# A change to a kernel

A Trainium2 kernel in raw Bass. Each change is traced through the code before it is run; then its result is given, and at the end why.

## The inputs

From the reference program:

~~~python
D_MODEL = 2048
BATCH = 1
SEQ = 256
DEPTH = 2
DEC_BATCH = 8
DEC_SEQ = 8
PAST_LEN = 2048
PAGE_SIZE = 128
N_EVEN = (DEPTH + 1) // 2
N_ODD = DEPTH // 2
EPS = 1e-6
CONV_W = 4
W_LRU = D_MODEL // 2
LRU_BLOCKS = 16
LRU_BS = W_LRU // LRU_BLOCKS
LRU_C = 8.0
H_GLA = 4
DK_GLA = D_MODEL // (4 * H_GLA)
DV_GLA = D_MODEL // (2 * H_GLA)
GLA_RANK = 16
GLA_TAU = 16.0
GLA_CHUNK = 64
_HK = H_GLA * DK_GLA
_HV = H_GLA * DV_GLA
SPLIT0 = (W_LRU, 2 * W_LRU, 2 * W_LRU + _HK, 2 * W_LRU + 2 * _HK, 2 * W_LRU + 2 * _HK + _HV, 2 * W_LRU + 2 * _HK + 2 * _HV)
IN0_COLS = 2 * W_LRU + 2 * _HK + 2 * _HV + GLA_RANK
MIX0 = W_LRU + _HV
M_PROJ = 2
D_INNER = M_PROJ * D_MODEL
H_M = 4
DH_M = D_INNER // H_M
QKV_BS = 4
M_CHUNK = 64
N_GROUPS = 4
E_PER_GROUP = 4
N_EXPERTS = N_GROUPS * E_PER_GROUP
TOP_K_FINE = 2
D_EXPERT = 256
kernel_name = 'hawk_gla_mlstm_hmoe_step'
~~~

The reference program's inputs, by name, type and shape:

~~~text
x_prompt: float32 [1, 256, 2048]
x_sample: float32 [8, 8, 2048]
state_lru_conv: float32 [1, 8, 3, 1024]
state_lru_h: float32 [1, 8, 1024]
state_gla_S: float32 [1, 8, 4, 128, 256]
state_mlstm_conv: float32 [1, 8, 3, 4096]
state_mlstm_C: float32 [1, 8, 4, 1024, 1024]
state_mlstm_n: float32 [1, 8, 4, 1024]
state_mlstm_m: float32 [1, 8, 4]
norm_mix_g: float32 [2, 2048]
norm_ffn_g: float32 [2, 2048]
norm_final_g: float32 [2048]
l0_w_in: float32 [1, 2048, 5136]
l0_lru_conv_w: float32 [1, 4, 1024]
l0_lru_conv_b: float32 [1, 1024]
l0_lru_wa: float32 [1, 16, 64, 64]
l0_lru_ba: float32 [1, 1024]
l0_lru_wx: float32 [1, 16, 64, 64]
l0_lru_bx: float32 [1, 1024]
l0_lru_lam: float32 [1, 1024]
l0_gla_wa2: float32 [1, 16, 512]
l0_gla_ba2: float32 [1, 512]
l0_gla_norm_g: float32 [1, 1024]
l0_w_out: float32 [1, 2048, 2048]
l1_w_up: float32 [1, 2048, 8192]
l1_conv_w: float32 [1, 4, 4096]
l1_conv_b: float32 [1, 4096]
l1_wq: float32 [1, 1024, 4, 4]
l1_wk: float32 [1, 1024, 4, 4]
l1_wv: float32 [1, 1024, 4, 4]
l1_w_ig: float32 [1, 12288, 4]
l1_b_ig: float32 [1, 4]
l1_w_fg: float32 [1, 12288, 4]
l1_b_fg: float32 [1, 4]
l1_skip: float32 [1, 4096]
l1_norm_g: float32 [1, 4096]
l1_w_down: float32 [1, 4096, 2048]
moe_w_rg: float32 [2, 2048, 4]
moe_b_rg: float32 [2, 4]
moe_w_re: float32 [2, 2048, 16]
moe_b_re: float32 [2, 16]
moe_w_gate: float32 [2, 16, 2048, 256]
moe_w_up: float32 [2, 16, 2048, 256]
moe_w_down: float32 [2, 16, 256, 2048]
~~~

## The kernel

This version passes the check below. Parts that the changes do not touch are left out, as marked.

~~~python
from contextlib import ExitStack, contextmanager
import concourse.bass as bass
from concourse import mybir
ALU = mybir.AluOpType
ACT = mybir.ActivationFunctionType
AX_X = mybir.AxisListType.X
F32 = mybir.dt.float32
BF16 = mybir.dt.bfloat16
P = 128
D = 2048
T_P = 256
B = 8
T_S = 8
T = T_P + B * T_S
# ... lines 15 to 17 left out
DC = D // P
W_LRU = 1024
LC = W_LRU // P
# ... lines 21 to 25 left out
XA, GA, QA, KA, VA, GG, AL = 0, 8, 16, 20, 24, 32, 40
DI = 4096
QB = 4
IC = DI // P
DH = DI // H
HC = DH // P
NE, NG, EG = 16, 4, 4
# ... lines 33 to 35 left out
SLOT = 2048
NSLOT = 8
KPS = 4
TPB = 4
# ... lines 40 to 50 left out
PCOL = {}
for _i, _tile in enumerate(PARAM_TILES):
    _at = 0
    for _n, _k in _tile:
        PCOL[_n] = _i * P + _at
        _at += _k
class Signals:
# ... lines 58 to 63 left out
    def take(self):
        if not self.held and self.next > len(self.sems) - self.MOST:
            numbers = [s.num for s in self.sems]
            with self.nc.Block() as block:
                @block.gpsimd
                def _(pool):
                    pool.sem_clear(range(min(numbers), max(numbers) + 1))
# ... lines 71 to 75 left out
def signal(m, name):
    yield m.signals.take()
    m.signals.held -= 1
class Mem:
    def __init__(self, nc, ctx):
        self.signals = Signals(nc)
        def sb(name, shape, dt=F32):
            return ctx.enter_context(nc.sbuf_tensor(name, shape, dt))
        self.x = sb("x_resid", [P, DC, T])
        self.xn = sb("x_norm", [P, DC * T])
        self.ring = sb("ring", [P, NSLOT * SLOT])
        self.arena = sb("arena", [P, 21600])
        self.ident = sb("ident", [P, P])
        self.identb = sb("identb", [P, P], BF16)
        self.ones = sb("ones", [P, P])
        self.causal = sb("causal", [P, P])
# ... lines 92 to 98 stand in the diff
        self.psum = ctx.enter_context(nc.psum_tensor("psum", [P, 8, 512], F32))
        self.XN = self.xn[:, :].rearrange("p (c t) -> p c t", t=T)
def view(buf, at, *shape):
    n = 1
    for s in shape:
        n *= s
    v = buf[:, at:at + n]
# ... lines 106 to 109 left out
def param(m, name, i=0):
    return m.prm[:, PCOL[name] + i:PCOL[name] + i + 1]
def setup(nc, m, I):
    x_tok = view(m.arena, 0, 3, D)
    prow = view(m.arena, 3 * D, len(PARAM_TILES), P)
    with signal(m, "rows_in") as rows_in, signal(m, "consts") as consts, signal(m, "turned") as turned, \
            signal(m, "copied") as copied, nc.Block() as block:
        @block.sync
        def _(sp):
            sp.dma_start(x_tok[:, 0:2, :], I["x_prompt"].rearrange("a (j p) d -> p (a j) d", p=P)).then_inc(rows_in, 16)
            sp.dma_start(x_tok[0:64, 2, :], I["x_sample"].rearrange("b t d -> (b t) d")).then_inc(rows_in, 16)
            for i, tile in enumerate(PARAM_TILES):
                at = 0
                for name, k in tile:
                    src = I[name]
                    letters = " ".join("abcd"[:len(src.shape)])
                    src = src.rearrange(f"{letters} -> ({letters})") if len(src.shape) > 1 else src
                    sp.dma_start(prow[at:at + k, i, :], src.rearrange("(k p) -> k p", p=P)).then_inc(rows_in, 16)
# ... lines 128 to 149 left out
        def _(pe):
# ... lines 151 to 159 left out
            for i, tile in enumerate(PARAM_TILES):
                k = sum(n for _, n in tile)
                pe.wait_ge(copied, DC - 8 + i + 1)
                pe.transpose(m.psum[:, i, 0:k], prow[0:k, i, :], m.ident[0:k, 0:k]).then_inc(turned, 1)
        @block.scalar
        def _(act):
            for c in range(DC):
                act.wait_ge(turned, c + 1)
                act.copy(m.x[:, c, :], m.psum[:, c % 8, 0:T]).then_inc(copied, 1)
            for i, tile in enumerate(PARAM_TILES):
                k = sum(n for _, n in tile)
                act.wait_ge(turned, DC + i + 1)
                act.copy(m.prm[:, i * P:i * P + k], m.psum[:, i, 0:k]).then_inc(copied, 1)
def rmsnorm(nc, m, gain, at, out):
    sq = view(m.ring, 0, 2, T)
    rstd = view(m.ring, 2 * T, T)
    with signal(m, "squared") as squared, signal(m, "summed") as summed, signal(m, "root") as root, \
            nc.Block() as block:
        @block.scalar
        def _(act):
            for c in range(DC):
                if c >= 2:
                    act.wait_ge(summed, c - 1)
                act.activation(sq[:, c % 2, :], m.x[:, c, :], ACT.Square).then_inc(squared, 1)
            act.wait_ge(root, 1)
            act.activation(rstd, rstd, ACT.Sqrt).then_inc(root, 1)
        @block.tensor
        def _(pe):
            for c in range(DC):
                pe.wait_ge(squared, c + 1)
                pe.matmul(m.psum[:, 0, 0:T], m.ones[:, :], sq[:, c % 2, :], start=(c == 0),
                          stop=(c == DC - 1)).then_inc(summed, 1)
        @block.vector
        def _(dve):
            dve.wait_ge(summed, DC)
# ... lines 195 to 201 left out
def linear(nc, m, weights, kc, rhs, copy_to=None, gate=None):
# ... lines 203 to 209 left out
    with ExitStack() as ctx:
# ... lines 211 to 215 left out
        by_act = signals("by_act", cbs)
        by_dve = signals("by_dve", cbs)
        block = ctx.enter_context(nc.Block())
        @block.sync
        def _(sp):
            def load(i, s):
                col = (i * cbs + s // kg) * width
                sp.dma_start(slots[:, s, :, :], w[:, s % kg, :, bass.ds(col, width)]).then_inc(landed[s], 16)
            for s in range(NSLOT):
                load(0, s)
            with sp.Fori(1, passes) as i:
                for s in range(NSLOT):
                    if s % kg < kg - 1:
                        sp.wait_ge(used[s], i)
                    else:
                        sp.wait_ge(tile_done[s // kg], i * TPB)
                    load(i, s)
        @block.tensor
        def _(pe):
            with pe.Fori(0, passes) as i:
                for s in range(NSLOT):
                    cb, g = s // kg, s % kg
                    pe.wait_ge(landed[s], i * 16 + 16)
                    if g == 0:
                        if copy_to is not None:
                            pe.wait_ge(by_act[cb], i * 2 + 2)
                        pe.wait_ge(by_dve[cb], i * TPB + TPB)
                    for k in range(KPS):
                        for t in range(TPB):
                            mm = pe.matmul(m.psum[:, cb * TPB + t, 0:T], slots[:, s, k, t * P:(t + 1) * P],
                                           rhs(g * KPS + k), start=(g == 0 and k == 0),
                                           stop=(g == kg - 1 and k == KPS - 1))
                            if g == kg - 1 and k == KPS - 1:
                                mm.then_inc(tile_done[cb], 1)
# ... lines 250 to 252 left out
        def _(act):
            if copy_to is not None:
                for cb in range(cbs):
                    act.sem_inc(by_act[cb], 2)
                with act.Fori(0, passes) as i:
                    for cb in range(cbs):
                        for t in range(0, TPB, 2):
                            act.wait_ge(tile_done[cb], i * TPB + (t + 1))
                            act.copy(copy_to((i * cbs + cb) * TPB + t),
                                     m.psum[:, cb * TPB + t, 0:T]).then_inc(by_act[cb], 1)
            elif gate is not None:
                with act.Fori(0, passes) as i:
                    for cb in range(cbs):
                        for t in range(TPB):
                            act.wait_ge(tile_done[cb], i * TPB + (t + 1))
                            if t >= 2:
                                act.wait_ge(by_dve[cb], i * TPB + (TPB + t - 1))
                            elif cb:
# ... lines 271 to 278 stand in the diff
                dve.sem_inc(by_dve[cb], TPB)
            with dve.Fori(0, passes) as i:
                for cb in range(cbs):
                    for t in range(TPB):
                        n = (i * cbs + cb) * TPB + t
                        ps = m.psum[:, cb * TPB + t, 0:T]
                        if copy_to is not None:
                            if t % 2:
                                dve.wait_ge(tile_done[cb], i * TPB + (t + 1))
# ... lines 288 to 294 stand in the diff
                            dve.tensor_tensor(x, x, ps, ALU.add).then_inc(by_dve[cb], 1)
def moe(nc, m, I, layer):
    xn = m.XN
    logit = view(m.small, 0, 3, 20)
    rank = view(m.small, 64, 4)
    bias = view(m.small, 72, 20)
    wr = view(m.ring, 0, DC, 20)
# ... lines 302 to 306 left out
    gt16 = view(m.ring, 4096, T)
    gb = view(m.arena, 0, NE, T)
    hid = view(m.arena, NE * T, NE, 2, T)
    ex = view(m.arena, 3 * NE * T, 2, T)
    up = view(m.arena, 3 * NE * T + 2 * T, 2, T)
    with signal(m, "w_in") as w_in, signal(m, "init") as init, signal(m, "logits") as logits, \
            signal(m, "to_exp") as to_exp, signal(m, "expd") as expd, signal(m, "gated") as gated, \
            signal(m, "turned") as turned, signal(m, "gt_done") as gt_done, signal(m, "spread") as spread, \
            signal(m, "kept") as kept, nc.Block() as block:
        @block.sync
        def _(sp):
            sp.dma_start(wr[:, :, 0:NG], I["moe_w_rg"][layer].rearrange("(c p) g -> p c g", p=P)).then_inc(w_in, 16)
            sp.dma_start(wr[:, :, NG:20], I["moe_w_re"][layer].rearrange("(c p) g -> p c g", p=P)).then_inc(w_in, 16)
            sp.dma_start(bias[:, 0:NG], I["moe_b_rg"][layer].partition_broadcast(P)).then_inc(w_in, 16)
            sp.dma_start(bias[:, NG:20], I["moe_b_re"][layer].partition_broadcast(P)).then_inc(w_in, 16)
        @block.gpsimd
        def _(pool):
            for g in range(4):
                pool.memset(rank[:, g:g + 1], float(4 - g))
            pool.memset(logit[:, :, :], 0.0)
            pool.drain().then_inc(init, 1)
        @block.tensor
        def _(pe):
            pe.wait_ge(w_in, 64)
            for j, (t0, n) in enumerate(TILES):
                for c in range(DC):
                    mm = pe.matmul(m.psum[0:n, j, 0:20], xn[:, c, t0:t0 + n], wr[:, c, :], start=(c == 0),
                                   stop=(c == DC - 1))
            mm.then_inc(logits, 1)
            pe.wait_ge(gated, 1)
            for j, (t0, n) in enumerate(TILES):
                mm = pe.transpose(m.psum[0:NE, 3, t0:t0 + n], gates[0:n, j, :, :].rearrange("p g e -> p (g e)"),
# ... lines 339 to 347 left out
        def _(act):
            act.wait_ge(to_exp, 1)
            act.activation(tmp[3], tmp[3], ACT.Exp).then_inc(expd, 1)
            act.wait_ge(to_exp, 2)
            act.activation(tmp[9], tmp[9], ACT.Exp).then_inc(expd, 1)
            for e in range(NE):
                act.wait_ge(spread, e + 1)
                act.copy(gb[:, e, :], m.psum[:, 4 + e % 4, 0:T]).then_inc(kept, 1)
        @block.vector
        def _(dve):
# ... lines 358 to 395 left out
            dve.wait_ge(expd, 2)
# ... lines 397 to 404 left out
            dve.reciprocal(s1, s1)
# ... lines 406 to 412 left out
            dve.tensor_copy(gt16[0:NE, :], m.psum[0:NE, 3, 0:T]).then_inc(gt_done, 1)
    wg = I["moe_w_gate"][layer].rearrange("e (g k p) f -> e p g k f", k=KPS, p=P)
    wu = I["moe_w_up"][layer].rearrange("e (g k p) f -> e p g k f", k=KPS, p=P)
    wd = I["moe_w_down"][layer].rearrange("e (k p) n -> e p k n", p=P)
    slots = view(m.ring, 0, NSLOT, KPS, 512)
    down = view(m.ring, 4 * SLOT, 2, D)
    with ExitStack() as ctx:
        landed = [ctx.enter_context(signal(m, f"gate_up_landed{s}")) for s in range(4)]
        used = [ctx.enter_context(signal(m, f"gate_up_used{s}")) for s in range(3)]
        down_landed = ctx.enter_context(signal(m, "down_landed"))
        hidden_raw = ctx.enter_context(signal(m, "hidden_raw"))
        expd = ctx.enter_context(signal(m, "expd"))
        up_kept = ctx.enter_context(signal(m, "up_kept"))
        hidden = ctx.enter_context(signal(m, "hidden"))
        down_done = ctx.enter_context(signal(m, "down_done"))
        added = ctx.enter_context(signal(m, "added"))
# ... lines 429 to 448 stand in the diff
                for s in range(4):
                    pe.wait_ge(landed[s], e * 32 + 32)
                    if s == 0 and not (isinstance(e, int) and e == 0):
                        pe.wait_ge(hidden, e * 2)
                    for k in range(KPS):
                        for t in range(TPB):
                            mm = pe.matmul(m.psum[:, t, 0:T], slots[:, s, k, t * P:(t + 1) * P], xn[:, s * KPS + k, :],
# ... lines 456 to 459 left out
            def project_down(e):
                pe.wait_ge(hidden, e * 2 + 2)
                pe.wait_ge(down_landed, e * 16 + 16)
                for n in range(DC):
                    if isinstance(e, int) and e == 0 and n < 4:
                        pass
                    else:
                        pe.wait_ge(added, e * DC + (n - 3))
                    for k in range(2):
                        rhs = hid[:, e, k, :] if isinstance(e, int) else hid[:, bass.ds(e, 1), k, :].squeeze(1)
                        mm = pe.matmul(m.psum[:, 4 + n % 4, 0:T], down[:, k, n * P:(n + 1) * P], rhs, start=(k == 0),
                                       stop=(k == 1))
                    mm.then_inc(down_done, 1)
# ... lines 473 to 475 left out
            with pe.Fori(2, NE) as e:
                gate_up(e)
                project_down(e - 1)
            project_down(NE - 1)
        @block.scalar
        def _(act):
            act.wait_ge(hidden_raw, 1)
            for f in range(2):
                act.activation(ex[:, f, :], m.psum[:, f, 0:T], ACT.Silu).then_inc(expd, 1)
            with act.Fori(1, NE) as e:
                act.wait_ge(hidden_raw, e + 1)
                act.wait_ge(hidden, e * 2)
                for f in range(2):
                    act.activation(ex[:, f, :], m.psum[:, f, 0:T], ACT.Silu).then_inc(expd, 1)
        @block.vector
        def _(dve):
            def hidden_values(e):
# ... lines 493 to 497 left out
                for f in range(2):
                    dve.wait_ge(expd, e * 2 + (f + 1))
                    h = hid[:, e, f, :] if isinstance(e, int) else hid[:, bass.ds(e, 1), f, :].squeeze(1)
                    dve.tensor_tensor(h, up[:, f, :], ex[:, f, :], ALU.mult).then_inc(hidden, 1)
            def add_down(e):
                for n in range(DC):
                    dve.wait_ge(down_done, e * DC + (n + 1))
# ... lines 505 to 518 left out
        def _(pe):
            for i, (a, k) in enumerate(tiles):
                pe.transpose(m.psum[0:k, i, 0:P], columns[:, a:a + k], m.ident[:, :]).then_inc(turned, 1)
        @block.scalar
        def _(act):
            for i, (a, k) in enumerate(tiles):
                act.wait_ge(turned, i + 1)
                act.copy(stage[0:k, i, :], m.psum[0:k, i, 0:P]).then_inc(copied, 1)
# ... lines 527 to 537 left out
def convolve(nc, m, xin, xout, pad, rows, state, chunks, w_name, b_name, cols, ctx_name):
    with signal(m, "state_in") as state_in, signal(m, "turned") as turned, signal(m, "copied") as copied, \
            nc.Block() as block:
        @block.sync
        def _(sp):
            sp.dma_start(rows[0:24, :], state.rearrange("a b r d -> (a b r) d")).then_inc(state_in, 16)
        @block.tensor
        def _(pe):
            pe.wait_ge(state_in, 16)
            for c in range(chunks):
                if c >= 8:
                    pe.wait_ge(copied, c - 7)
                pe.transpose(m.psum[:, c % 8, 0:24], rows[0:24, c * P:(c + 1) * P], m.ident[0:24, 0:24]).then_inc(turned, 1)
        @block.vector
        def _(dve):
# ... lines 553 to 564 left out
            for j in reversed(range(CW)):
                d = CW - 1 - j
                with dve.Fori(0, chunks) as c:
                    def at(v):
                        return v[:, bass.ds(c, 1)].squeeze(1)
                    w = m.prm[:, bass.ds(c + (PCOL[w_name] + j * chunks), 1)]
                    s_out = at(xout[:, :, T_P:T]).rearrange("p (b t) -> p b t", b=B)
                    if d == 0:
                        bias = m.prm[:, bass.ds(c + PCOL[b_name], 1)]
                        dve.tensor_scalar(at(xout[:, :, 0:T_P]), at(xin[:, :, 0:T_P]), w, bias, ALU.mult, ALU.add)
                        dve.tensor_scalar(s_out, at(pad[:, :, :, 3:11]), w, bias, ALU.mult, ALU.add)
# ... lines 576 to 580 left out
def rg_lru(nc, m, I, O):
    proj = view(m.arena, 0, IN0C + 1, T)
    pad = view(m.arena, 13120, LC, B, 11)
    wa = view(m.arena, 14000, LC, P)
    wx = view(m.arena, 15100, LC, P)
    rows = view(m.arena, 16200, W_LRU)
    cols = view(m.arena, 17300, 27 * LC)
    xc, r, g, a, b, h = (view(m.ring, 2560 * i, LC, T) for i in range(6))
    convolve(nc, m, proj[:, XA:XA + LC], xc, pad, rows, I["state_lru_conv"], LC, "l0_lru_conv_w", "l0_lru_conv_b", cols, "l0")
# ... lines 590 to 597 stand in the diff
    add0 = view(m.small, 96, LC, B)
    with signal(m, "blank") as blank, signal(m, "w_in") as w_in, signal(m, "negs") as negs, \
            signal(m, "prod") as prod, signal(m, "expd") as expd, signal(m, "sig") as sig, \
            signal(m, "pwr") as pwr, signal(m, "om") as om, signal(m, "ge") as ge, nc.Block() as block:
        @block.gpsimd
        def _(pool):
            pool.memset(wa, 0.0)
            pool.memset(wx, 0.0)
            pool.drain().then_inc(blank, 1)
        @block.sync
        def _(sp):
            sp.wait_ge(blank, 1)
            for w, name in ((wa, "l0_lru_wa"), (wx, "l0_lru_wx")):
                src = I[name].rearrange("a (c two) i o -> two i (a c) o", two=2)
                sp.dma_start(w[0:64, :, 0:64], src[0]).then_inc(w_in, 16)
                sp.dma_start(w[64:128, :, 64:128], src[1]).then_inc(w_in, 16)
        @block.tensor
        def _(pe):
            pe.wait_ge(w_in, 64)
            for q, w in enumerate((wa, wx)):
                for c in range(LC):
                    if q:
                        pe.wait_ge(expd, 2 + c + 1)
                    pe.matmul(m.psum[:, c, 0:T], w[:, c, :], xc[:, c, :], start=True, stop=True).then_inc(prod, 1)
        @block.scalar
        def _(act):
            act.wait_ge(negs, 1)
            act.activation(tl, tl, ACT.Exp, scale=-1.0).then_inc(expd, 1)
            act.drain()
            act.activation(tl, tl, ACT.Ln, bias=1.0).then_inc(expd, 1)
# ... lines 628 to 648 stand in the diff
            dve.tensor_scalar(c8, lam, -1.0, 0.0, ALU.mult, ALU.max)
            dve.drain()
            dve.tensor_tensor(c8, c8, tl, ALU.add)
# ... lines 652 to 662 stand in the diff
            dve.tensor_tensor(h, a, a, ALU.mult)
            dve.drain()
# ... lines 665 to 677 stand in the diff
            dve.drain()
            dve.tensor_tensor(b[:, :, T_P:T:T_S], b[:, :, T_P:T:T_S], add0, ALU.add)
            dve.memset(a[:, :, T_P:T:T_S], 0.0)
            dve.memset(a[:, :, 0:1], 0.0)
# ... lines 682 to 697 stand in the diff
    proj = view(m.arena, 0, IN0C + 1, T)
    bc, t1, qe, ke, qi, kh, ab = (view(m.ring, 1280 * i, H, T) for i in range(7))
    vt = view(m.ring, 8960, 3, H, DV)
    kt = view(m.ring, 12032, 3, H, DK)
    att = view(m.ring, 13568, H, 3, P)
    sp_ = view(m.ring, 15104, H, DV)
    ebl = view(m.small, 0, H, 16)
# ... lines 705 to 707 left out
    osb = proj[:, QA:QA + 8]
# ... lines 709 to 711 left out
    with signal(m, "w_in") as w_in, signal(m, "prod") as prod, signal(m, "zd") as zd, \
            signal(m, "lnd") as lnd, signal(m, "dd") as dd, signal(m, "ee") as ee, nc.Block() as block:
        @block.sync
        def _(sp):
            sp.dma_start(wa2[0:RANK, :], I["l0_gla_wa2"].rearrange("a r n -> (a r) n")).then_inc(w_in, 16)
            sp.wait_ge(w_in, 16)
        @block.tensor
        def _(pe):
            pe.wait_ge(w_in, 16)
            for h in range(H):
                pe.matmul(m.psum[:, h, 0:T], wa2[0:RANK, h * DK:(h + 1) * DK], proj[0:RANK, AL, :], start=True,
                          stop=True).then_inc(prod, 1)
        @block.scalar
        def _(act):
            act.wait_ge(zd, 1)
            act.activation(ab, ab, ACT.Exp, scale=-1.0)
            act.drain()
            act.activation(ab, ab, ACT.Ln, bias=1.0).then_inc(lnd, 1)
            act.wait_ge(dd, 1)
            act.activation(qe, t1, ACT.Exp)
            act.activation(ke, t1, ACT.Exp, scale=-1.0)
            act.activation(qi, bc, ACT.Exp).then_inc(ee, 1)
            act.wait_ge(dd, 2)
            act.activation(kh, t1, ACT.Exp)
            act.activation(ebl, ebl, ACT.Exp).then_inc(ee, 1)
# ... lines 737 to 769 left out
        def _(sp):
            for b in range(B):
                sp.dma_start(ss[:, b, :, :], I["state_gla_S"][0, b].rearrange("h d e -> d h e")).then_inc(st_in, 16)
            sp.wait_ge(st_in, 16 * B)
# ... lines 774 to 785 left out
        def _(dve):
            for j, (t0, n) in enumerate(TILES):
                dve.wait_ge(turned, j + 1)
                dve.tensor_copy(vt[0:n, j].rearrange("p h e -> p (h e)"),
                                m.psum[0:n, 2 * j:2 * j + 2, :].rearrange("p a b -> p (a b)"))
            for j, (t0, n) in enumerate(TILES[0:2]):
                dve.wait_ge(turned, 4 + j)
                dve.tensor_copy(kt[0:n, j].rearrange("p h e -> p (h e)"), m.psum[0:n, 6 + j, :])
# ... lines 794 to 882 left out
    sq = view(m.ring, 0, 8, T)
    rs = view(m.ring, 2560, H, T)
    sg = view(m.ring, 5120, 8, T)
    with signal(m, "sqd") as sqd, signal(m, "summed") as summed, signal(m, "root") as root, \
            signal(m, "expd") as expd, signal(m, "stored") as stored, nc.Block() as block:
        @block.sync
        def _(sp):
            for b in range(B):
                sp.dma_start(O["s_gla_S"][0, b].rearrange("h d e -> d h e"), ss[:, b, :, :]).then_inc(stored, 16)
            sp.dma_start(O["p_gla_S"][0, 0].rearrange("h d e -> d h e"), sp_).then_inc(stored, 16)
            sp.wait_ge(stored, 16 * (B + 1))
# ... lines 894 to 900 stand in the diff
        def _(pe):
            pe.wait_ge(sqd, 1)
            for h in range(H):
                for e in range(2):
                    mm = pe.matmul(m.psum[:, h, 0:T], m.ones[:, :], sq[:, 2 * h + e, :], start=(e == 0), stop=(e == 1))
                mm.then_inc(summed, 1)
        @block.vector
        def _(dve):
            for h in range(H):
# ... lines 910 to 927 stand in the diff
    proj = view(m.arena, 0, IN0C + 1, T)
    w_in = I["l0_w_in"][0]
    linear(nc, m, w_in[:, 0:IN0C * P], DC, lambda k: m.XN[:, k, :],
           copy_to=lambda n: proj[:, bass.ds(n, 1), :].squeeze(1))
    wt = view(m.ring, 0, DC, RANK)
    with signal(m, "tail_in") as tail_in, signal(m, "tail") as tail, nc.Block() as block:
        @block.sync
        def _(sp):
            sp.dma_start(wt, w_in[:, IN0C * P:IN0].rearrange("(k p) n -> p k n", p=P)).then_inc(tail_in, 16)
        @block.tensor
        def _(pe):
            pe.wait_ge(tail_in, 16)
            for k in range(DC):
                mm = pe.matmul(m.psum[0:RANK, 0, 0:T], wt[:, k, :], m.XN[:, k, :], start=(k == 0), stop=(k == DC - 1))
            mm.then_inc(tail, 1)
        @block.scalar
        def _(act):
            act.wait_ge(tail, 1)
            act.copy(proj[0:RANK, AL, :], m.psum[0:RANK, 0, 0:T])
def final_norm(nc, m, O):
    y = view(m.arena, 0, DC, T)
    rmsnorm(nc, m, "norm_final_g", 0, y)
    y_tok = view(m.arena, DC * T, 3, D)
    with signal(m, "turned") as turned, signal(m, "copied") as copied, signal(m, "stored") as stored, \
            nc.Block() as block:
# ... lines 953 to 964 left out
        def _(act):
            q = 0
            for j, (t0, n) in enumerate(TILES):
                for g in range(4):
                    act.wait_ge(turned, q + 1)
                    act.copy(y_tok[0:n, j, g * 512:(g + 1) * 512], m.psum[0:n, q % 8, :]).then_inc(copied, 1)
                    q += 1
        @block.sync
        def _(sp):
            outs = [O["y_prompt"][0, 0:P, :], O["y_prompt"][0, P:T_P, :], O["y_sample"].rearrange("b t d -> (b t) d")]
            for j, (t0, n) in enumerate(TILES):
                sp.wait_ge(copied, 4 * (j + 1))
                sp.dma_start(outs[j], y_tok[0:n, j, :]).then_inc(stored, 16)
            sp.wait_ge(stored, 48)
def mlstm(nc, m, I, O):
    xm = view(m.arena, 0, IC, T)
    xc = view(m.arena, IC * T, IC, T)
    linear(nc, m, I["l1_w_up"][0][:, 0:DI], DC, lambda k: m.XN[:, k, :],
           copy_to=lambda n: xm[:, bass.ds(n, 1), :].squeeze(1))
    pad = view(m.ring, 0, IC, B, 11)
    state_rows = view(m.ring, 2816, DI)
    cols = view(m.ring, 7000, 27 * IC)
    convolve(nc, m, xm, xc, pad, state_rows, I["state_mlstm_conv"], IC, "l1_conv_w", "l1_conv_b", cols, "l1")
    store_columns(nc, m, cols, 27 * IC, [
# ... lines 989 to 995 stand in the diff
                sp.dma_start(w, I[name][0].rearrange("(c b) i o -> (b i) c o", c=IC)).then_inc(w_in, 16)
            sp.wait_ge(w_in, 48)
# ... lines 998 to 1016 stand in the diff
    blk = view(m.small, 384, 32)
    wg = view(m.ring, 8192, 3, IC, 8)
    bg, bgf = view(m.small, 416, 1), view(m.small, 417, 1)
    gate_tok = view(m.small, 420, 3, 8)
    u_col = view(m.small, 448, 3, H)
    def expand(dve, h, which):
# ... lines 1023 to 1028 left out
    with signal(m, "w_in") as w_in, signal(m, "blk_done") as blk_done, nc.Block() as block:
        @block.sync
        def _(sp):
            for i in range(3):
                for j, name in enumerate(("l1_w_ig", "l1_w_fg")):
                    src = I[name][0, i * DI:(i + 1) * DI, :].rearrange("(c p) g -> p c g", p=P)
                    sp.dma_start(wg[:, i, :, 4 * j:4 * j + 4], src).then_inc(w_in, 16)
            sp.dma_start(bg[0:4, :], I["l1_b_ig"].rearrange("a g -> g a")).then_inc(w_in, 16)
            sp.dma_start(bgf[0:4, :], I["l1_b_fg"].rearrange("a g -> g a")).then_inc(w_in, 16)
            sp.wait_ge(w_in, 8 * 16)
        @block.gpsimd
        def _(pool):
            pool.memset(blk, 1.0)
            pool.drain()
            pool.affine_select(blk, blk, [[-QB, 32]], ALU.is_ge, 0.0, base=0, channel_multiplier=1)
            pool.drain()
            pool.affine_select(blk, blk, [[QB, 32]], ALU.is_ge, 0.0, base=QB - 1, channel_multiplier=-1)
    for h in range(H):
        with signal(m, "expanded") as expanded, signal(m, "prod") as prod, signal(m, "kept") as kept, \
                signal(m, "v_kept") as v_kept, nc.Block() as block:
            @block.vector
            def _(dve):
                expand(dve, h, 3).then_inc(expanded, 1)
                for c in range(HC):
                    dve.wait_ge(prod, 3 * c + 3)
                    dve.tensor_copy(xm[:, h * HC + c, :], m.psum[:, 3 * (c % 2) + 2, 0:T]).then_inc(v_kept, 1)
            @block.scalar
            def _(act):
                for c in range(HC):
                    for i, dst in enumerate((q_f, k_f)):
                        act.wait_ge(prod, 3 * c + i + 1)
                        act.copy(dst[:, c, :], m.psum[:, 3 * (c % 2) + i, 0:T]).then_inc(kept, 1)
# ... lines 1061 to 1070 left out
        with signal(m, "gates_done") as gates_done, nc.Block() as block:
            @block.tensor
            def _(pe):
                for j, (t0, n) in enumerate(TILES):
                    for i in range(3):
                        for c in range(HC):
                            src = (q_f[:, c], k_f[:, c], xm[:, h * HC + c])[i]
# ... lines 1078 to 1081 left out
            def _(dve):
                dve.wait_ge(gates_done, 1)
                for j, (t0, n) in enumerate(TILES):
                    if h == 0:
                        dve.tensor_copy(gate_tok[0:n, j, :], m.psum[0:n, j, 0:8])
                    else:
                        dve.tensor_tensor(gate_tok[0:n, j, :], gate_tok[0:n, j, :], m.psum[0:n, j, 0:8], ALU.add)
# ... lines 1089 to 1095 left out
    with signal(m, "turned") as turned, signal(m, "e1") as e1, signal(m, "e2") as e2, \
# ... lines 1097 to 1099 left out
        def _(sp):
            with nc.allow_non_contiguous_dma(reason="32 values"):
                sp.dma_start(m0[0:H, :], I["state_mlstm_m"][0].rearrange("b h -> h b")).then_inc(m_in, 16)
                sp.wait_ge(m_done, 1)
                sp.dma_start(O["p_m_m"].rearrange("a b h -> h (a b)"), ml[0:H, 0:1]).then_inc(m_out, 16)
                sp.dma_start(O["s_m_m"][0].rearrange("b h -> h b"), ml[0:H, 1:9]).then_inc(m_out, 16)
            sp.wait_ge(m_out, 32)
# ... lines 1107 to 1131 left out
        def _(act):
# ... lines 1133 to 1135 left out
            act.activation(ws, ws, ACT.Ln, bias=1.0).then_inc(e1, 1)
# ... lines 1137 to 1140 left out
            act.activation(lf, lf, ACT.Exp, scale=-1.0).then_inc(e2, 1)
# ... lines 1142 to 1191 left out
    with signal(m, "n_in") as n_in, signal(m, "turned") as turned, nc.Block() as block:
        @block.sync
        def _(sp):
            src = I["state_mlstm_n"].rearrange("a b h (c p) -> (a b h c) p", p=P)
            for i in range(2):
                sp.dma_start(n_rows[:, i, :], src[i * P:(i + 1) * P, :]).then_inc(n_in, 16)
        @block.tensor
        def _(pe):
            pe.wait_ge(n_in, 32)
            for i in range(2):
                mm = pe.transpose(m.psum[:, 0, i * P:(i + 1) * P], n_rows[:, i, :], m.ident[:, :])
            mm.then_inc(turned, 1)
        @block.vector
        def _(dve):
            dve.wait_ge(turned, 1)
            dve.tensor_copy(n0.rearrange("p b h c -> p (b h c)"), m.psum[:, 0, 0:2 * P])
# ... lines 1208 to 1220 left out
    for h in range(H):
        xm_h, xc_h = xm[:, h * HC:(h + 1) * HC], xc[:, h * HC:(h + 1) * HC]
        with signal(m, "expanded") as expanded, signal(m, "prod") as prod, signal(m, "kept") as kept, \
                nc.Block() as block:
            @block.vector
            def _(dve):
                expand(dve, h, 2).then_inc(expanded, 1)
            @block.scalar
            def _(act):
                for c in range(HC):
                    for i, dst in enumerate((q_f, k_f)):
                        act.wait_ge(prod, 2 * c + i + 1)
                        act.activation(dst[:, c, :], m.psum[:, 2 * (c % 4) + i, 0:T], ACT.Copy,
                                       scale=1.0 if i == 0 else DH ** -0.5).then_inc(kept, 1)
# ... lines 1235 to 1243 left out
        with signal(m, "scored") as scored, signal(m, "spread") as spread, signal(m, "arg") as arg, \
# ... lines 1245 to 1270 left out
            def _(act):
                for a in range(3):
                    n = TILES[a][1]
                    act.wait_ge(arg, a + 1)
                    act.activation(s_t[a][0:n, :], s_t[a][0:n, :], ACT.Exp, scale=-1.0).then_inc(weight, 1)
# ... lines 1276 to 1353 left out
        with signal(m, "num") as num, signal(m, "c_done") as c_done, signal(m, "c_kept") as c_kept, \
                signal(m, "stored") as stored, nc.Block() as block:
            @block.tensor
            def _(pe):
                for c in range(HC):
                    ps = m.psum[:, c // 2, (c % 2) * T_P:(c % 2 + 1) * T_P]
# ... lines 1360 to 1372 left out
            def _(dve):
                for c in range(HC):
                    if c % 2 == 0:
                        dve.wait_ge(num, c + 2)
                    dve.tensor_tensor(xm_h[:, c, 0:T_P], m.psum[:, c // 2, (c % 2) * T_P:(c % 2 + 1) * T_P],
                                      rden[:, 0:T_P], ALU.mult)
            @block.scalar
            def _(act):
                for i in range(2 * HC):
                    act.wait_ge(c_done, i + 1)
                    act.copy(c_slot[:, i // 2, (i % 2) * 512:(i % 2 + 1) * 512], m.psum[:, 4 + i % 4, :]).then_inc(c_kept, 1)
            @block.sync
            def _(sp):
                for c in range(HC):
                    sp.wait_ge(c_kept, 2 * c + 2)
                    sp.dma_start(O["p_m_C"][0, 0, h, c * P:(c + 1) * P, :], c_slot[:, c, :]).then_inc(stored, 16)
                sp.wait_ge(stored, 16 * HC)
# ... lines 1390 to 1392 left out
        with ExitStack() as ctx:
# ... lines 1394 to 1405 left out
            def _(sp):
                def load(b, c):
                    sp.dma_start(c_slot[:, c, :], one(c_in, b)[h, c]).then_inc(landed[c], 16)
# ... lines 1409 to 1455 left out
            def _(act):
                act.sem_inc(k_kept, 1)
                with act.Fori(0, B) as b:
                    act.wait_ge(turned, b * 2 + 1)
                    act.copy(k72[0:ROWS72, :], m.psum[0:ROWS72, 1:3, :].rearrange("p a b -> p (a b)")).then_inc(k_kept, 1)
# ... lines 1461 to 1477 left out
        sq = view(m.ring, 0, HC, T)
        mean = view(m.ring, 2560, T)
        with signal(m, "summed") as summed, signal(m, "centred") as centred, signal(m, "sqd") as sqd, \
                signal(m, "root") as root, nc.Block() as block:
# ... lines 1482 to 1491 left out
            def _(act):
                for c in range(HC):
                    act.wait_ge(centred, c + 1)
                    act.activation(sq[:, c, :], xm_h[:, c, :], ACT.Square).then_inc(sqd, 1)
                act.wait_ge(root, 1)
                act.activation(mean, mean, ACT.Sqrt).then_inc(root, 1)
            @block.vector
            def _(dve):
# ... lines 1500 to 1509 left out
                dve.reciprocal(mean, mean)
                dve.drain()
                for c in range(HC):
                    dve.scalar_tensor_tensor(xm_h[:, c, :], xm_h[:, c, :], param(m, "l1_norm_g", h * HC + c), mean,
                                             ALU.mult, ALU.mult)
                dve.drain()
                for c in range(HC):
                    dve.scalar_tensor_tensor(xm_h[:, c, :], xc_h[:, c, :], param(m, "l1_skip", h * HC + c),
                                             xm_h[:, c, :], ALU.mult, ALU.add)
    store_columns(nc, m, n_new.rearrange("p b h c -> p (b h c)"), 9 * H * HC, [
# ... lines 1520 to 1532 stand in the diff
    linear(nc, m, I["l1_w_down"][0], IC, lambda k: xm[:, k, :])
def build(nc, I, O):
    with ExitStack() as ctx:
        m = Mem(nc, ctx)
        proj = view(m.arena, 0, IN0C + 1, T)
        setup(nc, m, I)
        rmsnorm(nc, m, "norm_mix_g", 0, m.XN)
# ... lines 1540 to 1542 left out
        linear(nc, m, I["l0_w_out"][0], DC, lambda k: proj[:, GA + k if k < 8 else GG + k - 8, :])
        rmsnorm(nc, m, "norm_ffn_g", 0, m.XN)
        moe(nc, m, I, 0)
        rmsnorm(nc, m, "norm_mix_g", DC, m.XN)
        mlstm(nc, m, I, O)
        rmsnorm(nc, m, "norm_ffn_g", DC, m.XN)
# ... lines 1549 to 1551 left out
state_mlstm_m norm_mix_g norm_ffn_g norm_final_g l0_w_in l0_lru_conv_w l0_lru_conv_b l0_lru_wa l0_lru_ba l0_lru_wx
l0_lru_bx l0_lru_lam l0_gla_wa2 l0_gla_ba2 l0_gla_norm_g l0_w_out l1_w_up l1_conv_w l1_conv_b l1_wq l1_wk l1_wv l1_w_ig
# ... lines 1554 to 1574 left out
~~~

## The check

Each version is built for the chip and then run in the instruction-level simulator with its race detector on. The run must end, and the outputs must be finite and agree with the reference within bounds. A version can fail by a data race, a semaphore race, a deadlock, NaN or inf, wrong values, a read of memory that it has not written, or a refusal by the build. The simulator fills memory that was never written with NaN and refuses most reads of bytes that still belong to an earlier tile. The race detector takes semaphore waits and drains, with what follows from them, as order. Queue order serves between TensorE's matmuls and transposes, except in the row-tile case below; on another engine it does not order a compute instruction's write after an earlier compute instruction's read, whatever the distance. It also counts as data races, when nothing orders them, two engines on one PSUM bank and 32-partition quadrant, reads included; two matmuls from different row tiles of one tiling mode into one bank and quadrant; and two Pool instructions in which different Q7 cores both read or both write the same 16 partitions, the cores being counted from each operand's start partition. A wait on an engine's compute instruction covers its earlier compute instructions. Most reads of SBUF or PSUM bytes last written under another tensor's name are refused, padding included.

## Change 1, to the kernel above

~~~diff
--- before.py
+++ after.py
@@ -92,7 +92,7 @@
         self.causal32 = sb("causal32", [P, P])
         self.causal8 = sb("causal8", [64, 64])
         self.prm = sb("params", [P, len(PARAM_TILES) * P])
-        self.neg = sb("negated", [P, 2 * LC + 2 * LC])
+        self.neg = sb("negated", [P, 2 * LC])
         self.keep32 = sb("keep32", [P, T])
         self.small = sb("small", [P, 1088])
         self.rows = sb("gate_rows", [4, 7 * T])
@@ -271,8 +271,7 @@
                                 act.wait_ge(by_dve[cb - 1], i * TPB + (TPB + t + 3))
                             else:
                                 act.wait_ge(by_dve[cbs - 1], i * TPB + TPB)
-                            act.activation(e[:, t % 2, :], m.psum[:, cb * TPB + t, 0:T], ACT.Exp,
-                                           scale=-1.0).then_inc(by_act[cb], 1)
+                            act.activation(e[:, t % 2, :], m.psum[:, cb * TPB + t, 0:T], ACT.Silu).then_inc(by_act[cb], 1)
         @block.vector
         def _(dve):
             for cb in range(cbs):
@@ -288,7 +287,7 @@
                                 dve.tensor_copy(copy_to(n), ps).then_inc(by_dve[cb], 2)
                         elif gate is not None:
                             dve.wait_ge(by_act[cb], i * TPB + (t + 1))
-                            gate(dve, ps, e[:, t % 2, :], n).then_inc(by_dve[cb], 1)
+                            gate(dve, e[:, t % 2, :], n).then_inc(by_dve[cb], 1)
                         else:
                             dve.wait_ge(tile_done[cb], i * TPB + (t + 1))
                             x = m.x[:, bass.ds(n, 1), :].squeeze(1)
@@ -429,20 +428,26 @@
         block = ctx.enter_context(nc.Block())
         @block.sync
         def _(sp):
-            def load(e):
-                first = isinstance(e, int)
+            def load_gate_up(e):
+                fixed = isinstance(e, int)
                 for s in range(4):
-                    if not first:
+                    if not (fixed and e == 0):
                         sp.wait_ge(used[s] if s < 3 else hidden_raw, e)
                     for at, w in ((0, wg), (FE, wu)):
-                        src = w[e, :, s, :, :] if first else w[bass.ds(e, 1), :, s, :, :].squeeze(0)
+                        src = w[e, :, s, :, :] if fixed else w[bass.ds(e, 1), :, s, :, :].squeeze(0)
                         sp.dma_start(slots[:, s, :, at:at + FE], src).then_inc(landed[s], 16)
-            load(0)
-            sp.dma_start(down, wd[0]).then_inc(down_landed, 16)
-            with sp.Fori(1, NE) as e:
-                load(e)
-                sp.wait_ge(down_done, e * DC)
-                sp.dma_start(down, wd[bass.ds(e, 1), :, :, :].squeeze(0)).then_inc(down_landed, 16)
+            def load_down(e):
+                fixed = isinstance(e, int)
+                if not (fixed and e == 0):
+                    sp.wait_ge(down_done, e * DC)
+                sp.dma_start(down, wd[e] if fixed else wd[bass.ds(e, 1), :, :, :].squeeze(0)).then_inc(down_landed, 16)
+            load_gate_up(0)
+            load_down(0)
+            load_gate_up(1)
+            with sp.Fori(2, NE) as e:
+                load_gate_up(e)
+                load_down(e - 1)
+            load_down(NE - 1)
         @block.tensor
         def _(pe):
             def gate_up(e):
@@ -590,8 +595,8 @@
     store_columns(nc, m, cols, 27 * LC, [
         (0, 3 * LC, O["p_lru_conv"].rearrange("a b r (c p) -> (a b r c) p", p=P)),
         (3 * LC, 27 * LC, O["s_lru_conv"].rearrange("a b r (c p) -> (a b r c) p", p=P))])
-    c8 = m.neg[:, 2 * LC:3 * LC]
-    tl = m.neg[:, 3 * LC:4 * LC]
+    c8 = m.neg[:, 0:LC]
+    tl = m.neg[:, LC:2 * LC]
     lam = m.prm[:, PCOL["l0_lru_lam"]:PCOL["l0_lru_lam"] + LC]
     h0 = m.prm[:, PCOL["state_lru_h"]:PCOL["state_lru_h"] + B * LC].rearrange("p (b c) -> p c b", b=B)
     hl = view(m.small, 0, 9 * LC)
@@ -628,21 +633,19 @@
             for q, dst in enumerate((r, g)):
                 for c in range(LC):
                     act.wait_ge(prod, q * LC + c + 1)
-                    act.activation(dst[:, c, :], m.psum[:, c, 0:T], ACT.Exp, scale=-1.0,
-                                   bias=m.neg[:, q * LC + c:q * LC + c + 1]).then_inc(expd, 1)
+                    act.activation(dst[:, c, :], m.psum[:, c, 0:T], ACT.Sigmoid,
+                                   bias=param(m, ("l0_lru_ba", "l0_lru_bx")[q], c)).then_inc(expd, 1)
             act.wait_ge(sig, 1)
             for c in range(LC):
                 act.activation(a[:, c, :], r[:, c, :], ACT.Exp, scale=c8[:, c:c + 1]).then_inc(pwr, 1)
             for c in range(LC):
                 act.activation(b[:, c, :], r[:, c, :], ACT.Tanh, scale=c8[:, c:c + 1]).then_inc(pwr, 1)
-            act.wait_ge(ge, 1)
-            act.activation(r, r, ACT.Exp, scale=-2.0 * 0.7978845608028654).then_inc(ge, 1)
+            act.drain()
+            act.activation(r, proj[:, GA:GA + LC], ACT.Gelu_apprx_tanh).then_inc(ge, 1)
             act.wait_ge(om, 1)
             act.activation(b, b, ACT.Sqrt, scale=-1.0).then_inc(om, 1)
         @block.vector
         def _(dve):
-            dve.tensor_scalar(m.neg[:, 0:LC], m.prm[:, PCOL["l0_lru_ba"]:PCOL["l0_lru_ba"] + LC], -1.0, None, ALU.mult)
-            dve.tensor_scalar(m.neg[:, LC:2 * LC], m.prm[:, PCOL["l0_lru_bx"]:PCOL["l0_lru_bx"] + LC], -1.0, None, ALU.mult)
             dve.scalar_tensor_tensor(tl, lam, -1.0, lam, ALU.mult, ALU.max)
             dve.drain().then_inc(negs, 1)
             dve.wait_ge(expd, 2)
@@ -652,11 +655,6 @@
             dve.drain()
             dve.tensor_scalar(c8, c8, -8.0, None, ALU.mult)
             dve.wait_ge(expd, 2 + 2 * LC)
-            for v in (r, g):
-                dve.tensor_scalar(v, v, 1.0, None, ALU.add)
-            dve.drain()
-            for v in (r, g):
-                dve.reciprocal(v, v)
             dve.drain().then_inc(sig, 1)
             dve.tensor_tensor(g, g, xc, ALU.mult)
             dve.wait_ge(pwr, LC)
@@ -665,13 +663,6 @@
             dve.wait_ge(pwr, 2 * LC)
             dve.scalar_tensor_tensor(b, h, 1.0, b, ALU.add, ALU.mult)
             dve.drain().then_inc(om, 1)
-            ga = proj[:, GA:GA + LC]
-            dve.tensor_tensor(xc, ga, ga, ALU.mult)
-            dve.drain()
-            dve.tensor_scalar(xc, xc, 0.044715, 1.0, ALU.mult, ALU.add)
-            dve.drain()
-            dve.tensor_tensor(r, xc, ga, ALU.mult)
-            dve.drain().then_inc(ge, 1)
             dve.wait_ge(om, 2)
             dve.tensor_tensor(b, b, g, ALU.mult)
             dve.tensor_tensor(add0, a[:, :, T_P:T:T_S], h0, ALU.mult)
@@ -682,16 +673,12 @@
             dve.drain()
             flat = "p c t -> p (c t)"
             dve.tensor_tensor_scan(h.rearrange(flat), a.rearrange(flat), b.rearrange(flat), 0.0, ALU.mult, ALU.add)
-            dve.wait_ge(ge, 2)
-            dve.tensor_scalar(r, r, 1.0, None, ALU.add)
-            dve.drain()
-            dve.reciprocal(r, r)
-            dve.drain()
-            dve.tensor_tensor(r, r, ga, ALU.mult)
+            dve.wait_ge(ge, 1)
+            dve.drain()
             dve.tensor_copy(hl[:, 0:LC], h[:, :, T_P - 1:T_P].squeeze(2))
             dve.tensor_copy(hl[:, LC:9 * LC].rearrange("p (b c) -> p c b", b=B), h[:, :, T_P + T_S - 1:T:T_S])
             dve.drain()
-            dve.tensor_tensor(ga, h, r, ALU.mult)
+            dve.tensor_tensor(proj[:, GA:GA + LC], h, r, ALU.mult)
     store_columns(nc, m, hl, 9 * LC, [(0, LC, O["p_lru_h"].rearrange("a b (c p) -> (a b c) p", p=P)),
                                       (LC, 9 * LC, O["s_lru_h"].rearrange("a b (c p) -> (a b c) p", p=P))])
 def gla(nc, m, I, O):
@@ -894,7 +881,7 @@
         @block.scalar
         def _(act):
             act.activation(sq, osb, ACT.Square).then_inc(sqd, 1)
-            act.activation(sg, proj[:, GG:GG + 8], ACT.Exp, scale=-1.0).then_inc(expd, 1)
+            act.activation(sg, proj[:, GG:GG + 8], ACT.Silu).then_inc(expd, 1)
             act.wait_ge(root, 1)
             act.activation(rs, rs, ACT.Sqrt).then_inc(root, 1)
         @block.tensor
@@ -910,18 +897,13 @@
                 dve.wait_ge(summed, h + 1)
                 dve.tensor_scalar(rs[:, h, :], m.psum[:, h, 0:T], 1.0 / DV, EPS, ALU.mult, ALU.add)
             dve.drain().then_inc(root, 1)
-            dve.wait_ge(expd, 1)
-            dve.tensor_scalar(sg, sg, 1.0, None, ALU.add)
-            dve.drain()
-            dve.reciprocal(sg, sg)
-            dve.drain()
-            dve.tensor_tensor(sg, sg, proj[:, GG:GG + 8], ALU.mult)
             dve.wait_ge(root, 2)
             dve.reciprocal(rs, rs)
             dve.drain()
             for c in range(8):
                 dve.scalar_tensor_tensor(osb[:, c, :], osb[:, c, :], param(m, "l0_gla_norm_g", c), rs[:, c // 2, :],
                                          ALU.mult, ALU.mult)
+            dve.wait_ge(expd, 1)
             dve.drain()
             dve.tensor_tensor(proj[:, GG:GG + 8], osb, sg, ALU.mult)
 def first_projection(nc, m, I):
@@ -989,7 +971,7 @@
         (0, 3 * IC, O["p_m_conv"].rearrange("a b r (c p) -> (a b r c) p", p=P)),
         (3 * IC, 27 * IC, O["s_m_conv"].rearrange("a b r (c p) -> (a b r c) p", p=P))])
     wq, wk, wv = (view(m.small, IC * QB * i, IC, QB) for i in range(3))
-    with signal(m, "expd") as expd, signal(m, "done") as done, signal(m, "w_in") as w_in, nc.Block() as block:
+    with signal(m, "w_in") as w_in, nc.Block() as block:
         @block.sync
         def _(sp):
             for w, name in ((wq, "l1_wq"), (wk, "l1_wk"), (wv, "l1_wv")):
@@ -998,19 +980,8 @@
         @block.scalar
         def _(act):
             for q in range(4):
-                act.activation(view(m.ring, HC * T * q, HC, T), xc[:, q * HC:(q + 1) * HC, :], ACT.Exp,
-                               scale=-1.0).then_inc(expd, 1)
-        @block.vector
-        def _(dve):
-            for q in range(4):
-                s = view(m.ring, HC * T * q, HC, T)
                 x = xc[:, q * HC:(q + 1) * HC, :]
-                dve.wait_ge(expd, q + 1)
-                dve.tensor_scalar(s, s, 1.0, None, ALU.add)
-                dve.drain()
-                dve.reciprocal(s, s)
-                dve.drain()
-                dve.tensor_tensor(x, x, s, ALU.mult)
+                act.activation(x, x, ACT.Silu)
     q_f = view(m.ring, 0, HC, T)
     k_f = view(m.ring, 2560, HC, T)
     bd = view(m.ring, 5120, 3, HC, P)
@@ -1520,13 +1491,7 @@
         (0, H * HC, O["p_m_n"].rearrange("a b h (c p) -> (a b h c) p", p=P)),
         (H * HC, 9 * H * HC, O["s_m_n"].rearrange("a b h (c p) -> (a b h c) p", p=P))])
     rmsnorm(nc, m, "norm_mix_g", DC, m.XN)
-    def gate_with_z(dve, ps, e, n):
-        dve.tensor_scalar(e, e, 1.0, None, ALU.add)
-        dve.drain()
-        dve.reciprocal(e, e)
-        dve.drain()
-        dve.tensor_tensor(e, e, ps, ALU.mult)
-        dve.drain()
+    def gate_with_z(dve, e, n):
         y = xm[:, bass.ds(n, 1), :].squeeze(1)
         return dve.tensor_tensor(y, y, e, ALU.mult)
     linear(nc, m, I["l1_w_up"][0][:, DI:2 * DI], DC, lambda k: m.XN[:, k, :], gate=gate_with_z)
~~~

### Trace

1. Hunks in order.
- `m.neg` shrinks from 4·LC = 32 to 2·LC = 16 columns.
- `linear`: the gate path's ACT function becomes Silu into `e`, and the DVE callback loses `ps`.
- `moe` sync queue: loads split into `load_gate_up` and `load_down`, reordered; semaphores `landed`, `used`, `hidden_raw`, `down_landed`, `down_done`.
- `rg_lru`: `c8` and `tl` move to columns 0:8 and 8:16; Sigmoid takes its bias from `m.prm`; Gelu runs on ACT into `r`; the DVE reciprocals and the `xc` polynomial go; `ge` is incremented once.
- `gla` tail: `sg` comes from Silu; the DVE chain goes and the `expd` wait moves.
- `mlstm`: Silu in place on `xc`; the DVE block and two signals go; `gate_with_z` shortens.

2. `m.neg`. Does any access pass column 15? `c8 = m.neg[:, 0:LC]` and `tl = m.neg[:, LC:2 * LC]` end at 16. The negated biases that held 0:16 lose both their writers and their only printed reader, the old `bias=m.neg[...]`. No other printed line names `m.neg`. The two ranges are disjoint.

3. `linear`, gate path. ACT waits `tile_done[cb] >= i*4+t+1`, reads the PSUM tile and writes `e[:, t%2]`. DVE waits `by_act[cb] >= i*4+t+1`, multiplies `y` by `e` and increments `by_dve[cb]`. Can ACT overwrite `e` too early? `by_dve` starts at 4. At t=2 ACT waits for i*4+5, so tile 0 is consumed; at t=3 for i*4+6. At t=0 with cb=1 it waits `by_dve[0] >= i*4+7`, so that bank group's tile 2 is consumed; t=1 needs 8, tile 3. At cb=0, pass i waits `by_dve[cbs-1] >= i*4+4`, all of the previous pass.
Can PE overwrite PSUM under ACT's read now that DVE no longer reads it? PE waits `by_dve[cb] >= i*4+4`; each such increment follows a `by_act` wait, so ACT's read is before it. The removed drains served the in-place chain on `e`; the remaining single multiply reads `e` after a wait, and each `y` is a distinct chunk of `xm`. The count per tile is still one. Values: silu(z) times y equals the old z·sigmoid(z)·y.

4. `moe` loads, gate and up. First trips: e=0 loads four slots with no wait, two DMAs each, so `landed[s]` reaches 32, which PE awaits as `e*32+32`. e=1 is the integer 1, so `wait_ge(used[s], 1)` is issued, slot 3 using `hidden_raw >= 1`. At e=2 the wait is 2; at e=15 it is 15, total 512 = 15·32+32. Could increments of two loads mix on `landed[s]`? Load e is issued only after the use of e-1, which followed PE's wait for e·32, so only one pair is in flight. The Trainium skill's DMA page warns about two in-flight DMAs sharing a semaphore; here the waiter asks for the whole pair's 32, so a partial fill cannot satisfy it.

5. `moe` loads, down. `load_down(0)` runs without a wait. In the loop at e=2, `load_down(1)` waits `down_done >= 16`, the end of `project_down(0)`; at e=15, `load_down(14)` waits 224; the last, `load_down(15)`, waits 240, reached by `project_down(14)` inside the PE loop. `down_landed` reaches 16·16 = 256, the value for e=15. Each expert is loaded exactly once: 0, 1 to 14, 15. The loop index `e - 1` goes into `bass.ds` and wait values, forms PE already uses through `project_down(e - 1)`.

6. Does the new queue order block? PE's printed loop does `gate_up(e)` and then `project_down(e - 1)`, finishing with `project_down(NE - 1)`. Its three preceding lines are left out; the loop implies experts 0 and 1 projected and down 0 consumed. Sync at e=2 needs `used >= 2` and `hidden_raw >= 2`, given by `gate_up(1)`, whose weights came before the loop. Then `load_down(1)` needs `project_down(0)`, which needs only down 0. PE's `gate_up(2)` needs gate weights already queued; `project_down(1)` needs down 1, queued next. Middle trip e=8: gate 8 needs gate-up 7, down 7 needs projection 6; PE has passed both before waiting. No cycle appears.

7. `rg_lru`, opening. DVE writes `tl`, drains, `negs`=1; ACT does Exp, drain, Ln, giving `expd`=2; DVE waits 2 before using `tl`. Sigmoid reads PSUM bank c after `prod >= q*8+c+1`. PE's second round waits `expd >= 3+c`, so bank c is consumed first. `param(...)` yields a [128,1] column of the parameters filled in `setup`, the same columns formerly negated; sigmoid(x+b) equals the old form.
DVE waits 2+16=18 and `drain().then_inc(sig, 1)` completes the scaled `c8`. ACT waits `sig` before reading `c8` and `r`, so its own Sigmoid writes are ordered through `expd` and DVE.

8. `r` reused by Gelu. Does Gelu overwrite `r` while Exp or Tanh still reads it? `act.drain()` now stands between them. No DVE line reads `r` before `dve.wait_ge(ge, 1)`. Gelu reads `proj[:, GA:GA+8]`; DVE overwrites that range only after the same wait. The old `ge` wait on ACT guarded the polynomial in `r`, which no longer exists. In this block DVE now only reads `xc`, for `g`.
`b`: Tanh, then `pwr` 16, DVE product, drain with `om`=1, Sqrt gives `om`=2, then `b*g`; `g` was finished before that drain. After the scan, the `ge` wait and `dve.drain()` precede reads of `h`. The tanh Gelu equals the removed x·sigmoid(1.5958·(x+0.044715x³)).

9. `gla` tail. ACT writes `sg` and increments `expd`; DVE waits for it and drains before `proj[:, GG:GG+8] = osb * sg`. That covers both the read of `sg` and ACT's read of GG. The drain finishes the in-place `osb` scaling. ACT's Square read of `osb` precedes `root`=2, on which DVE waited before writing `osb`.

10. `mlstm`. Four in-place Silu calls touch disjoint 2560-element quarters of `xc`, each with one identical pattern for input and output. They carry no semaphore; who orders later readers? The block's end: `first_projection` ends likewise with an unsignalled ACT copy whose `proj` later blocks consume, and `rg_lru` ends with a bare DVE write. The sync loads in this block write `m.small`, not `xc`. The removed ring scratch has no printed reader; `q_f`, `k_f`, and `wg` get their own writers, the body of `expand` being left out.

11. Legality: operands are fp32 in SBUF or PSUM on ACT; Silu already appears in `moe`. The ScalarE tables page of the Trainium skill limits a NEFF to 8 table sets; the function kinds printed (Exp, Ln, Sigmoid, Tanh, Gelu, Sqrt, Silu, with fillers) need at most seven. It does not say whether the simulator evaluates `Gelu_apprx_tanh` or how tightly.

12. Weighing. No step leaves an open fault. The riskiest new access is Gelu's write of `r` over ACT's own reads, closed by `act.drain()`; next is the reordered down load, closed by `sp.wait_ge(down_done, e * DC)`. Residual doubt lies in left-out lines and in the new activation functions. The forecast is a pass.

Verdict before the run: it passes the check (chance of passing: 88 in 100).

### Result

The version passed the check.

## Why change 1 passed

A near version failed with a data race:

~~~text
RaceCondition: Single-core race (core 0)
READ(ring) without proper synchronization with prior op WRITE(ring) which is DVE instruction #140, but this READ is only synchronized with DVE instructions through #139.
Prior Instruction I-1130 : DVE TensorScalarPtr out=[dt.float32@ring_set+12800:[[16384, 128], [1, 2560]]] in=[dt.float32@ring_set+7680:[[16384, 128], [1, 2560]], 0, dt.float32@ring_set+10240:[[16384, 128], [1, 2560]]] op0=AluOpType.mult reverse0=False op1=AluOpType.add reverse1=False apply_transpose=False is_tensor_scalar_addr=False is_scalar_tensor_tensor=True is_tensor_tensor_scan=True negate_second_output=False 
[cut]
~~~

From that version to this one:

~~~diff
--- before.py
+++ after.py
@@ -675,4 +675,5 @@
             dve.tensor_tensor_scan(h.rearrange(flat), a.rearrange(flat), b.rearrange(flat), 0.0, ALU.mult, ALU.add)
             dve.wait_ge(ge, 1)
+            dve.drain()
             dve.tensor_copy(hl[:, 0:LC], h[:, :, T_P - 1:T_P].squeeze(2))
             dve.tensor_copy(hl[:, LC:9 * LC].rearrange("p (b c) -> p c b", b=B), h[:, :, T_P + T_S - 1:T:T_S])
~~~

The place that could most easily have broken is the end of `rg_lru`. The scan writes `h`, and the next DVE line that reads it is `dve.tensor_copy(hl[:, 0:LC], h[:, :, T_P - 1:T_P].squeeze(2))`. Before the change, two drains stood between them, after the `r` add and after the reciprocal. The change deletes that chain and keeps one `dve.drain()` after `dve.wait_ge(ge, 1)`.

The wait alone does not order scan and copy: `ge` is incremented by ACT's Gelu, which follows `act.drain()` and nothing of the scan.

The near version lacks exactly that drain. Its message names the prior write as a DVE instruction with `is_tensor_tensor_scan=True`, output at `ring_set+12800`, which is 2560·5, the slot of `h`; the reader is synchronized only through DVE #139, the scan being #140. The reader's own line is cut, so the first `tensor_copy` is the likely one.

The deciding rule, from the check and the Trainium skill's VectorE page, is that same-engine order does not make a read after a write safe. The page measured stale reads on trn2 without a semaphore; the checker accepts a drain.

The trace in hindsight. The deciding step is 8: "After the scan, the `ge` wait and `dve.drain()` precede reads of `h`". It gives the right line but not that the wait alone is insufficient, and step 12 ranks Gelu's write of `r` as riskiest instead, closed by `act.drain()`.

Recounted: `landed` reaches 15·32+32 = 512, `down_landed` 256, the last `down_done` wait 15·16 = 240; `expd` 2+16 = 18.

Steps 6 and 10 rested partly on left-out lines: the three PE lines before the loop, and the body of `expand`. Step 11 left open whether Gelu is evaluated closely enough; the pass settles that, and the load order, for the simulator only.

To carry over. When a change deletes a chain of VectorE operations, check whether its drains also ordered an earlier write, such as a scan, before a later read on the same engine; a wait on another engine's semaphore does not replace them unless that increment follows the write.
